# Explicit per-step schedule for the scan pipeline, a split first weight load, and single-chunk slots for the whole last group

A Trainium2 kernel in Tile, reviewed for correctness before it was run.

## The reference

~~~python
import numpy as np
def setup_inputs():
    B, S, D = (16, 2048, 1024)
    return {'x': np.random.randn(B, S, D).astype(np.float32), 'w': np.random.randn(D, D).astype(np.float32), 'decay': (0.9 * np.random.rand(D) + 0.05).astype(np.float32)}
def reference(x, w, decay):
    B, S, D = x.shape
    xw = x @ w
    out = np.zeros_like(xw)
    out[:, 0, :] = xw[:, 0, :].copy()
    for t in range(1, S):
        out[:, t, :] = decay[None, :] * out[:, t - 1, :] + xw[:, t, :]
    return out.astype(np.float32)
import numpy as _np_drawn
_drawn = setup_inputs
def setup_inputs():
    _np_drawn.random.seed(47498954)
    return _drawn()
~~~

## The kernel before

This version passed the check below.

~~~python
import dataclasses
from contextlib import ExitStack
import concourse.bass as bass
import concourse.tile as tile
from concourse import mybir
from concourse._compat import with_exitstack
from concourse.masks import make_identity
FP32 = mybir.dt.float32
BF16 = mybir.dt.bfloat16
ALU = mybir.AluOpType
def _ap(ap_obj: bass.AP, new_ap, extra_offset=0):
    return dataclasses.replace(
        ap_obj,
        ap=[list(p) for p in new_ap],
        offset=ap_obj.offset + extra_offset,
    )
@with_exitstack
def kernel_body(
    ctx: ExitStack,
    tc: tile.TileContext,
    x: bass.AP,
    w: bass.AP,
    decay: bass.AP,
    out: bass.AP,
):
    nc = tc.nc
    pin = tc.keep_in_program_order
    B, S, D = x.shape
    assert w.shape == (D, D)
    NQ = 4
    P = 32
    CQ = D // NQ
    K = CQ // P
    M = K // 2
    TL = 512
    NJ = TL // P
    NC = S // TL
    R = K // 2
    CH = D // 2
    CR = CH // NQ
    const = ctx.enter_context(tc.tile_pool(name="const", bufs=1))
    sb = ctx.enter_context(tc.tile_pool(name="sb", bufs=1))
    psp = ctx.enter_context(tc.tile_pool(name="psp", bufs=1, space=bass.MemoryType.PSUM))
    turns = {}
    def ring(pool, name, count, shape, dtype=FP32):
        i = turns[name] = turns.get(name, -1) + 1
        return pool.tile(shape, dtype, name=f"{name}{i % count}")
    def quad(q):
        return slice(q * P, (q + 1) * P)
    chunks = [(b, c * TL) for b in range(B) for c in range(NC)]
    nch = len(chunks)
    groups = [[c, c + 1] for c in range(0, nch, 2)]
    for g in groups:
        assert chunks[g[0]][0] == chunks[g[1]][0]
    dec = const.tile([128, K], FP32, name="dec")
    dec2 = psp.tile([128, 512], FP32, name="dec2")
    wsb = const.tile([128, K, K, NQ, P], BF16, name="wsb")
    wcols = wsb.rearrange("p k (h r) q i -> p k h q r i", h=2)
    def ot_tile(nj):
        return ring(sb, "ot", 4, [128, nj, CR])
    xb_of = {}
    xw_of = {}
    xt_of = {}
    def load(c, q, j0=0, j1=NJ):
        b, t0 = chunks[c]
        if c not in xb_of:
            xb_of[c] = ring(sb, "xb", 3, [128, NJ, CQ], BF16)
        pin(nc.gpsimd.dma_start(
            out=xb_of[c][quad(q), j0:j1],
            in_=_ap(x, [[D, P], [P * D, j1 - j0], [1, CQ]],
                    (b * S + t0 + j0 * P) * D + q * CQ)))
    def turn(c, j0=0, j1=NJ):
        if c not in xw_of:
            xw_of[c] = ring(sb, "xw", 2, [128, M, NJ, P, 2], BF16)
        src = xb_of[c][:, j0:j1].rearrange("p j c -> p (j c)").bitcast(FP32)
        dst = xw_of[c].rearrange("p m j i e -> p (m j i e)").bitcast(FP32)
        pin(nc.vector.transpose(
            out=dst.rearrange("p (m j i) -> p j m i", m=M, i=P)[:, j0:j1],
            in_=src.rearrange("p (j m c) -> p j m c", m=M, c=P)))
    def part(c, copy, m0, m1, j0=0, j1=NJ):
        if c not in xt_of:
            xt_of[c] = ring(sb, "xt", 5, [128, M, 2, TL], BF16)
        src = xw_of[c][:, m0:m1, j0:j1].rearrange("p m j i e -> p m e (j i)")
        pin(copy(out=xt_of[c][:, m0:m1, :, j0 * P:j1 * P], in_=src))
    def matmul(ps, n, k, xt, t0=0, t1=TL, start=0):
        pin(nc.tensor.matmul(
            out=ps[:, t0:t1],
            lhsT=wsb[:, k, n].rearrange("p q i -> p (q i)"),
            rhs=xt[:, k // 2, k % 2, t0:t1],
            start=(k == 0 and t0 == start),
            stop=(k == K - 1),
        ))
    last = {}
    class Tile:
        def __init__(self, g, n, ps, ot):
            self.b, self.t0 = chunks[g[0]]
            self.T = TL * len(g)
            self.n, self.ps, self.ot = n, ps, ot
            self.final = g == [nch - 1]
            if len(g) == 2:
                self.paired = n % R != R - 1
            else:
                self.paired = n % 2 == 0 and not (self.final and n == K - 2)
            self.so = ring(sb, "so", 4, [128, 2 * TL + 2])
            self.prev = None if self.t0 == 0 else last[n]
            if self.t0 + self.T < S:
                last[n] = const.tile([128, 1], FP32, name=f"keep{n}", bufs=2)
                self.keep = last[n]
            else:
                self.keep = None
        def decayed(self, src):
            h = ring(sb, "h", 4, [128, TL])[:, 0:self.T // 2]
            pin(nc.scalar.activation(
                out=h, in_=src, func=mybir.ActivationFunctionType.Copy,
                scale=dec[:, self.n:self.n + 1]))
            return h
        def pair(self):
            if not self.paired:
                return
            T = self.T
            self.xs = ring(sb, "xs", 3, [128, 2 * TL])[:, 0:T]
            pin(nc.scalar.copy(out=self.xs, in_=self.ps))
            g = self.decayed(self.ps[:, 0:T:2])
            if self.prev is None:
                pin(nc.gpsimd.memset(self.so[:, 1:2], 0.0))
            else:
                pin(nc.scalar.copy(out=self.so[:, 1:2], in_=self.prev))
            pin(nc.gpsimd.tensor_tensor(
                out=self.xs[:, 1:T:2], in0=g, in1=self.xs[:, 1:T:2], op=ALU.add))
        def scan(self):
            T, n, so = self.T, self.n, self.so
            if self.paired:
                pin(nc.vector.tensor_tensor_scan(
                    out=so[:, 3:T + 2:2],
                    data0=dec2[:, n:n + 1].to_broadcast([128, T // 2]),
                    data1=self.xs[:, 1:T:2],
                    initial=0.0 if self.prev is None else self.prev,
                    op0=ALU.mult,
                    op1=ALU.add,
                ))
            else:
                parts = self.ps if isinstance(self.ps, tuple) else (self.ps,)
                size = T // len(parts)
                before = 0.0 if self.prev is None else self.prev
                for i, ps in enumerate(parts):
                    t = 2 + i * size
                    pin(nc.vector.tensor_tensor_scan(
                        out=so[:, t:t + size],
                        data0=dec[:, n:n + 1].to_broadcast([128, size]),
                        data1=ps,
                        initial=before,
                        op0=ALU.mult,
                        op1=ALU.add,
                    ))
                    before = so[:, t + size - 1:t + size]
        def complete(self):
            T, so = self.T, self.so
            if self.paired:
                h = self.decayed(so[:, 1:T + 1:2])
                pin(nc.gpsimd.tensor_tensor(
                    out=so[:, 2:T + 2:2], in0=h, in1=self.xs[:, 0:T:2], op=ALU.add))
            if self.keep is not None:
                pin(nc.scalar.copy(out=self.keep, in_=so[:, T + 1:T + 2]))
        def back(self):
            T, n = self.T, self.n
            pin(nc.vector.transpose(
                out=self.ot[:, :, n % R * P:(n % R + 1) * P],
                in_=self.so[:, 2:T + 2].rearrange("p (i t) -> p i t", t=P)))
            if self.final:
                if n % 2:
                    self.store(n - 1, n + 1)
            elif n % R == R - 1:
                self.store(n + 1 - R, n + 1)
        def store(self, n0, n1):
            c0 = n0 % R * P
            size = (n1 - n0) * P
            for q in (0, 2, 1, 3):
                pin(nc.sync.dma_start(
                    out=_ap(out, [[D, P], [P * D, self.T // P], [1, size]],
                            (self.b * S + self.t0) * D + n0 // R * CH + q * CR + c0),
                    in_=self.ot[quad(q), :, c0:c0 + size]))
    room = [ot_tile(2 * NJ).rearrange("p j c -> p (j c)") for _ in range(2)]
    size = M * CH
    stage = {(0, 0): room[0][:, 0:size],
             (0, 1): room[0][:, size:size * 3 // 2].bitcast(BF16),
             (1, 0): room[1][:, 0:size // 2].bitcast(BF16),
             (1, 1): room[1][:, size // 2:size].bitcast(BF16)}
    def load_w(queue, h, e):
        for q in range(NQ):
            pin(queue.dma_start(
                out=stage[h, e][quad(q)].rearrange("p (m d) -> p m d", m=M),
                in_=_ap(w, [[2 * D, P], [2 * P * D, M], [1, CH]],
                        (q * CQ + e) * D + h * CH)))
    def settle(h, e, m, copy):
        src = stage[h, e][:, m * CH:(m + 1) * CH]
        pin(copy(out=wcols[:, 2 * m + e, h],
                 in_=src.rearrange("p (q r i) -> p q r i", q=NQ, r=R)))
    idle = const.tile([128, TL], BF16, name="idle")
    spare = ring(psp, "spare", 1, [128, TL])
    rows = const.tile([128, 2, P], FP32, name="rows")
    pin(nc.vector.memset(idle, 0.0))
    pin(nc.vector.memset(rows, 0.0))
    for _ in range(34):
        pin(nc.tensor.matmul(out=spare, lhsT=idle[:, 0:128], rhs=idle, start=True, stop=True))
    H = NJ // 2
    halves = ((0, H), (H, NJ))
    load_w(nc.sync, 0, 0)
    for q in range(NQ):
        pin(nc.sync.dma_start(
            out=rows[q * P:q * P + R],
            in_=_ap(decay, [[P, R], [CH, 2], [1, P]], q * CR)))
    for j0, j1 in halves:
        for q in range(NQ):
            load(0, q, j0, j1)
    load_w(nc.gpsimd, 0, 1)
    for j0, j1 in halves:
        for q in range(NQ):
            load(1, q, j0, j1)
    load_w(nc.gpsimd, 1, 0)
    load_w(nc.gpsimd, 1, 1)
    for q in range(NQ):
        load(2, q)
    def enter(c, j0, j1):
        turn(c, j0, j1)
        part(c, nc.vector.tensor_copy, 0, 2, j0, j1)
        part(c, nc.scalar.copy, 2, M, j0, j1)
    for e in range(2):
        for m in range(M):
            settle(0, e, m, nc.vector.tensor_copy if m < M // 2 else nc.scalar.copy)
        if e == 0:
            for j0, j1 in halves:
                enter(0, j0, j1)
    cols = const.tile([128, 2, P], FP32, name="cols")
    pin(nc.vector.transpose(out=cols, in_=rows))
    pin(nc.vector.tensor_copy(
        out=dec.rearrange("p (h r) -> p h r", h=2), in_=cols[:, :, 0:R]))
    pin(nc.vector.tensor_tensor(out=dec2[:, 0:K], in0=dec, in1=dec, op=ALU.mult))
    for j0, j1 in halves:
        enter(1, j0, j1)
    for m in range(M):
        settle(1, 0, m, nc.vector.tensor_copy)
    agenda = {}
    loads = []
    def at(step, f, *args):
        agenda.setdefault(step, []).append(lambda: f(*args))
    def turn_and_load(c):
        turn(c)
        if 2 <= c < nch - 3:
            loads.extend((c + 3, q) for q in range(NQ))
    for m in range(M):
        at(0, settle, 1, 1, m, nc.vector.tensor_copy)
    steps = {2: (3, 3, 4), 3: (4, 5, 5), 4: (7, 8, 10)}
    for gi, g in enumerate(groups):
        for l, c in enumerate(g):
            if c > 1:
                ahead = (-7, -6, -4) if l else (-11, -10, -8)
                when = steps.get(c, [gi * K + s for s in ahead])
                at(when[0], turn_and_load, c)
                at(when[1], part, c, nc.scalar.copy, 0, 2)
                at(when[2], part, c, nc.scalar.copy, 2, M)
    waiting = []
    def behind(new):
        if new is not None:
            new.pair()
        before = waiting[-1] if waiting else None
        if before is not None and before.paired:
            before.scan()
        if new is not None and not new.paired:
            new.scan()
        if before is not None:
            before.complete()
        waiting.append(new)
        if len(waiting) == 4:
            waiting.pop(0)
        for tl, lag in ((waiting[0] if len(waiting) == 3 else None, True),
                        (before, False)):
            if tl is not None and tl.paired == lag:
                tl.back()
    loads.extend((c, q) for c in (3, 4) for q in range(NQ))
    slots = [(g, n) for g in groups[:-1] for n in range(K)]
    slots += [(groups[-1], n) for n in range(R)]
    slots += [([c], n) for c in groups[-1] for n in range(R, K)]
    for step, (g, n) in enumerate(slots):
        T = TL * len(g)
        if n % R == 0:
            ot = ot_tile(NJ * len(g))
        if step == 0:
            heads = [ring(psp, "ps", 3, [128, T]) for _ in range(3)]
            firsts = [ps[:, 0:TL] for ps in heads] + [spare]
            for j0, j1 in halves:
                for k in range(0, K, 2):
                    for i in range(R):
                        matmul(firsts[i], i, k, xt_of[0], j0 * P, j1 * P)
            for k in range(1, K, 2):
                for i in range(R):
                    matmul(firsts[i], i, k, xt_of[0])
            for j0, j1 in halves:
                for i in range(2):
                    for k in range(K):
                        matmul(heads[i][:, TL:T], i, k, xt_of[1], j0 * P, j1 * P, j0 * P)
        if step < R:
            if n < 3:
                ps, second = heads[n], heads[n][:, TL:T]
            else:
                second = ring(psp, "ps", 3, [128, TL])
                ps = (spare, second)
            if n >= 2:
                for k in range(K):
                    matmul(second, n, k, xt_of[1])
        else:
            if len(g) == 2 or n % R < 3:
                ps = ring(psp, "ps", 3, [128, T])
            else:
                ps = ring(psp, "spare", 1, [128, TL])
            for k in range(K):
                for l, c in enumerate(g):
                    matmul(ps[:, l * TL:(l + 1) * TL], n, k, xt_of[c])
        behind(Tile(g, n, ps, ot))
        for f in agenda.pop(step, []):
            f()
        for _ in range(2 if len(loads) > NQ else 1):
            if loads:
                load(*loads.pop(0))
    behind(None)
    behind(None)
    assert not agenda and not loads
_INS = ['x', 'w', 'decay']
_OUTS = [((16, 2048, 1024), 'float32')]
def kernel(**inputs):
    import numpy as _np
    import concourse.bacc as _bacc
    import concourse.tile as _tile
    from concourse import mybir as _mybir
    from concourse.bass_utils import run_bass_kernel_spmd as _run
    nc = _bacc.Bacc("TRN2", target_bir_lowering=False, num_devices=1)
    arrays, args = {}, []
    for name in _INS:
        a = _np.ascontiguousarray(inputs[name])
        if a.dtype.kind in "iu":
            a = a.astype(_np.int64)
        arrays[f"in_{name}_dram"] = a
        args.append(nc.dram_tensor(f"in_{name}_dram", a.shape, _mybir.dt.from_np(a.dtype), kind="ExternalInput").ap())
    for i, (shape, dtype) in enumerate(_OUTS):
        dt = _mybir.dt.from_np(_np.dtype(dtype))
        args.append(nc.dram_tensor(f"out_{i}_dram", shape, dt, kind="ExternalOutput").ap())
    with _tile.TileContext(nc) as tc:
        kernel_body(tc, *args)
    r = _run(nc, [arrays], core_ids=[0])
    got = tuple(r.results[0][f"out_{i}_dram"] for i in range(len(_OUTS)))
    return got[0]
~~~

## The change

The change replaces the rolling `waiting` list with named deeds (pair, scan, complete, back, turn, part, settle, load). They are listed by hand for steps 0 to 8 and generated by `usual` afterwards, so that the pipeline's start can be tuned. The first quarter of `w` is loaded in two parts, half in fp32 through the sync queue and half cast to bf16 through gpsimd, so that chunk 0 can be turned sooner. The last group is processed one chunk at a time for all eight column blocks, with three of every four blocks on the paired path, except that `n == K - 2` of the final chunk is unpaired too. Each output store is issued when a `there` set shows that its blocks have been transposed back.

~~~diff
--- before.py
+++ after.py
@@ -91,17 +91,14 @@
             stop=(k == K - 1),
         ))
     last = {}
     class Tile:
-        def __init__(self, g, n, ps, ot):
+        def __init__(self, g, n, ps, ot, there):
             self.b, self.t0 = chunks[g[0]]
             self.T = TL * len(g)
-            self.n, self.ps, self.ot = n, ps, ot
+            self.n, self.ps, self.ot, self.there = n, ps, ot, there
             self.final = g == [nch - 1]
-            if len(g) == 2:
-                self.paired = n % R != R - 1
-            else:
-                self.paired = n % 2 == 0 and not (self.final and n == K - 2)
+            self.paired = n % R != R - 1 and not (self.final and n == K - 2)
             self.so = ring(sb, "so", 4, [128, 2 * TL + 2])
             self.prev = None if self.t0 == 0 else last[n]
             if self.t0 + self.T < S:
                 last[n] = const.tile([128, 1], FP32, name=f"keep{n}", bufs=2)
@@ -165,13 +162,13 @@
             T, n = self.T, self.n
             pin(nc.vector.transpose(
                 out=self.ot[:, :, n % R * P:(n % R + 1) * P],
                 in_=self.so[:, 2:T + 2].rearrange("p (i t) -> p i t", t=P)))
-            if self.final:
-                if n % 2:
-                    self.store(n - 1, n + 1)
-            elif n % R == R - 1:
-                self.store(n + 1 - R, n + 1)
+            self.there.add(n)
+            size = 2 if self.final else R
+            n0 = n // size * size
+            if self.there.issuperset(range(n0, n0 + size)):
+                self.store(n0, n0 + size)
         def store(self, n0, n1):
             c0 = n0 % R * P
             size = (n1 - n0) * P
             for q in (0, 2, 1, 3):
@@ -180,20 +177,22 @@
                             (self.b * S + self.t0) * D + n0 // R * CH + q * CR + c0),
                     in_=self.ot[quad(q), :, c0:c0 + size]))
     room = [ot_tile(2 * NJ).rearrange("p j c -> p (j c)") for _ in range(2)]
     size = M * CH
-    stage = {(0, 0): room[0][:, 0:size],
-             (0, 1): room[0][:, size:size * 3 // 2].bitcast(BF16),
-             (1, 0): room[1][:, 0:size // 2].bitcast(BF16),
-             (1, 1): room[1][:, size // 2:size].bitcast(BF16)}
-    def load_w(queue, h, e):
+    stage = {(0, 0, 0): room[0][:, 0:size // 2],
+             (0, 0, M // 2): room[0][:, size // 2:size * 3 // 4].bitcast(BF16),
+             (0, 1, 0): room[0][:, size:size * 3 // 2].bitcast(BF16),
+             (1, 0, 0): room[1][:, 0:size // 2].bitcast(BF16),
+             (1, 1, 0): room[1][:, size // 2:size].bitcast(BF16)}
+    def load_w(queue, h, e, m0=0, m1=M):
         for q in range(NQ):
             pin(queue.dma_start(
-                out=stage[h, e][quad(q)].rearrange("p (m d) -> p m d", m=M),
-                in_=_ap(w, [[2 * D, P], [2 * P * D, M], [1, CH]],
-                        (q * CQ + e) * D + h * CH)))
+                out=stage[h, e, m0][quad(q)].rearrange("p (m d) -> p m d", m=m1 - m0),
+                in_=_ap(w, [[2 * D, P], [2 * P * D, m1 - m0], [1, CH]],
+                        (q * CQ + m0 * 2 * P + e) * D + h * CH)))
     def settle(h, e, m, copy):
-        src = stage[h, e][:, m * CH:(m + 1) * CH]
+        m0 = M // 2 if (h, e) == (0, 0) and m >= M // 2 else 0
+        src = stage[h, e, m0][:, (m - m0) * CH:(m - m0 + 1) * CH]
         pin(copy(out=wcols[:, 2 * m + e, h],
                  in_=src.rearrange("p (q r i) -> p q r i", q=NQ, r=R)))
     idle = const.tile([128, TL], BF16, name="idle")
     spare = ring(psp, "spare", 1, [128, TL])
@@ -203,16 +202,17 @@
     for _ in range(34):
         pin(nc.tensor.matmul(out=spare, lhsT=idle[:, 0:128], rhs=idle, start=True, stop=True))
     H = NJ // 2
     halves = ((0, H), (H, NJ))
-    load_w(nc.sync, 0, 0)
+    load_w(nc.sync, 0, 0, 0, M // 2)
     for q in range(NQ):
         pin(nc.sync.dma_start(
             out=rows[q * P:q * P + R],
             in_=_ap(decay, [[P, R], [CH, 2], [1, P]], q * CR)))
     for j0, j1 in halves:
         for q in range(NQ):
             load(0, q, j0, j1)
+    load_w(nc.gpsimd, 0, 0, M // 2, M)
     load_w(nc.gpsimd, 0, 1)
     for j0, j1 in halves:
         for q in range(NQ):
             load(1, q, j0, j1)
@@ -223,14 +223,15 @@
     def enter(c, j0, j1):
         turn(c, j0, j1)
         part(c, nc.vector.tensor_copy, 0, 2, j0, j1)
         part(c, nc.scalar.copy, 2, M, j0, j1)
+    for m in range(2):
+        settle(0, 0, m, (nc.vector.tensor_copy, nc.scalar.copy)[m])
+    for j0, j1 in halves:
+        enter(0, j0, j1)
     for e in range(2):
-        for m in range(M):
-            settle(0, e, m, nc.vector.tensor_copy if m < M // 2 else nc.scalar.copy)
-        if e == 0:
-            for j0, j1 in halves:
-                enter(0, j0, j1)
+        for m in range(0 if e else 2, M):
+            settle(0, e, m, (nc.vector.tensor_copy, nc.scalar.copy)[m % 2])
     cols = const.tile([128, 2, P], FP32, name="cols")
     pin(nc.vector.transpose(out=cols, in_=rows))
     pin(nc.vector.tensor_copy(
         out=dec.rearrange("p (h r) -> p h r", h=2), in_=cols[:, :, 0:R]))
@@ -238,53 +239,61 @@
     for j0, j1 in halves:
         enter(1, j0, j1)
     for m in range(M):
         settle(1, 0, m, nc.vector.tensor_copy)
-    agenda = {}
-    loads = []
-    def at(step, f, *args):
-        agenda.setdefault(step, []).append(lambda: f(*args))
+    slots = [(g, n) for g in groups[:-1] for n in range(K)]
+    slots += [([c], n) for c in groups[-1] for n in range(K)]
+    tiles = []
     def turn_and_load(c):
         turn(c)
         if 2 <= c < nch - 3:
             loads.extend((c + 3, q) for q in range(NQ))
-    for m in range(M):
-        at(0, settle, 1, 1, m, nc.vector.tensor_copy)
-    steps = {2: (3, 3, 4), 3: (4, 5, 5), 4: (7, 8, 10)}
-    for gi, g in enumerate(groups):
-        for l, c in enumerate(g):
-            if c > 1:
-                ahead = (-7, -6, -4) if l else (-11, -10, -8)
-                when = steps.get(c, [gi * K + s for s in ahead])
-                at(when[0], turn_and_load, c)
-                at(when[1], part, c, nc.scalar.copy, 0, 2)
-                at(when[2], part, c, nc.scalar.copy, 2, M)
-    waiting = []
-    def behind(new):
-        if new is not None:
-            new.pair()
-        before = waiting[-1] if waiting else None
-        if before is not None and before.paired:
-            before.scan()
-        if new is not None and not new.paired:
-            new.scan()
-        if before is not None:
-            before.complete()
-        waiting.append(new)
-        if len(waiting) == 4:
-            waiting.pop(0)
-        for tl, lag in ((waiting[0] if len(waiting) == 3 else None, True),
-                        (before, False)):
-            if tl is not None and tl.paired == lag:
-                tl.back()
-    loads.extend((c, q) for c in (3, 4) for q in range(NQ))
-    slots = [(g, n) for g in groups[:-1] for n in range(K)]
-    slots += [(groups[-1], n) for n in range(R)]
-    slots += [([c], n) for c in groups[-1] for n in range(R, K)]
+    loads = [(c, q) for c in (3, 4) for q in range(NQ)]
+    deeds = {
+        "P": lambda s: tiles[s].pair(),
+        "S": lambda s: tiles[s].scan(),
+        "C": lambda s: tiles[s].complete(),
+        "B": lambda s: tiles[s].back(),
+        "T": turn_and_load,
+        "X": lambda c: part(c, nc.scalar.copy, 0, 2),
+        "Y": lambda c: part(c, nc.scalar.copy, 2, M),
+        "W": lambda m: settle(1, 1, m, nc.vector.tensor_copy),
+        "L": lambda i: load(*loads.pop(0)) if loads else None,
+    }
+    agenda = {
+        0: "P0 W0 W1 W2 W3 L L",
+        1: "P1 S0 L L",
+        2: "P2 S1 C0 L L",
+        3: "S2 S3 C1 C2 B0 B1 B3 L L",
+        4: "P4 C3 T2 X2 Y2 B2 L",
+        5: "P5 S4 C4 T3 X3 L",
+        6: "P6 S5 C5 Y3 B4 L",
+        7: "S6 S7 C6 B5 L",
+        8: "P8 C7 T4 X4 B6 B7 L",
+    }
+    later = {10: ["Y4"]}
+    for c in range(5, nch):
+        first = c // 2 * K
+        ahead = (7, 6, 4) if c % 2 else (11, 10, 8)
+        for letter, a in zip("TXY", ahead):
+            later.setdefault(first - a, []).append(f"{letter}{c}")
+    def usual(s):
+        paired = [t.paired for t in tiles]
+        do = [f"P{s}"] if paired[s] else []
+        if paired[s - 1]:
+            do.append(f"S{s - 1}")
+        if not paired[s]:
+            do.append(f"S{s}")
+        do.append(f"C{s - 1}")
+        if paired[s - 2]:
+            do.append(f"B{s - 2}")
+        if not paired[s - 1]:
+            do.append(f"B{s - 1}")
+        return do + later.get(s, []) + ["L"] * (2 if len(loads) > NQ else 1)
     for step, (g, n) in enumerate(slots):
         T = TL * len(g)
         if n % R == 0:
-            ot = ot_tile(NJ * len(g))
+            ot, there = ot_tile(NJ * len(g)), set()
         if step == 0:
             heads = [ring(psp, "ps", 3, [128, T]) for _ in range(3)]
             firsts = [ps[:, 0:TL] for ps in heads] + [spare]
             for j0, j1 in halves:
@@ -314,17 +323,15 @@
                 ps = ring(psp, "spare", 1, [128, TL])
             for k in range(K):
                 for l, c in enumerate(g):
                     matmul(ps[:, l * TL:(l + 1) * TL], n, k, xt_of[c])
-        behind(Tile(g, n, ps, ot))
-        for f in agenda.pop(step, []):
-            f()
-        for _ in range(2 if len(loads) > NQ else 1):
-            if loads:
-                load(*loads.pop(0))
-    behind(None)
-    behind(None)
-    assert not agenda and not loads
+        tiles.append(Tile(g, n, ps, ot, there))
+        for deed in agenda[step].split() if step in agenda else usual(step):
+            deeds[deed[0]](int(deed[1:] or 0))
+    end = len(slots)
+    for deed in f"C{end - 1} B{end - 1}".split():
+        deeds[deed[0]](int(deed[1:]))
+    assert not loads
 _INS = ['x', 'w', 'decay']
 _OUTS = [((16, 2048, 1024), 'float32')]
 def kernel(**inputs):
     import numpy as _np
~~~

## The check

The check is the build for the chip, then a run in the instruction-level simulator with its race detector on. The run must end, and the outputs must be finite and agree with the reference within bounds. The ways it can end:

A. it passes
B. a data race: two accesses to the same memory (SBUF, PSUM or DRAM) that nothing orders, a PSUM bank conflict among them
C. a semaphore race: a wait that different increments can meet, or an increment or clear that is not ordered with a wait and can change what the wait sees
D. deadlock or hang: instructions wait on each other for ever, whether the build finds the cycle, the simulator stops, or the run times out
E. NaN or inf turns up in an output or on the way
F. wrong values: finite, but they differ from the reference by more than the check allows
G. a read of memory that was never written or still holds another tile's data, or an access out of bounds
H. the build refuses the kernel: no space, an operand or instruction that the hardware rules do not allow, or a check of the builder such as low-precision accumulation
I. the chip stops the program with an error

## The review, before the run

Semaphores come from Tile and each engine's stream is pinned. The main risks are therefore a deed that is missing or out of order, a ring slot whose old tenant is still used after the new tenant's first write, and a wrong address.

**Deed coverage.** Steps 0 to 8 issue P for 0,1,2,4,5,6,8; S for 0 to 7; C for 0 to 7; and B for 0 to 7. `usual(9)` continues with P9, S8, C8, and `usual(10)` with P10, S9, C9, B8. Paired tiles go back at s+2 and unpaired ones at s+1. At the end, tiles 262 and 263 are unpaired. Step 262 issues S261, S262, C261, B260; step 263 issues S263, C262, B261, B262; the tail adds C263 and B263. Each deed occurs once, and each B follows its own S and C. B3 before C3 is harmless because both only read `so`.

**`so`, ring of 4.** New first write against the old tenant's last use: P4 (step 4) after B0 (3); P5 after B1 (3); P6 (6) after B2 (4); S7 (7) after B3 (3) and C3 (4); P8 after B4 (6); P9 after B5 (7); P10 after B6 (8); S11 after B7 and C7 (8). The steady state has more room.

**`xs`, ring of 3.** P4 follows C0, P5 follows C1, P6 follows C2 and P8 follows C4. Each `h` is consumed by the gpsimd add emitted right after it.

**PSUM.** `dec2`, `spare` and three two-bank `ps` slots fill eight banks. Every `ps` is read in its own step, by P or by an unpaired S. Step 3's `second` takes `heads[0]` after P0, and step 6 takes that slot after S3. In the last group `spare` is used at 251, 255, 259 and 263, each freed by that step's scan. The `start` flags are untouched; single-chunk slots start at column 0 with k=0.

**Input rings.** Initial loads (3,q) and (4,q) drain in steps 0 to 3, before T3 (step 5) and T4 (step 8). Loads of c+3 are queued by T of c, so an `xb` slot is always free in program order. `usual` counts `loads` before T extends the list, which could starve the queue. Walking it: (5,3) is issued at step 7 and T5 is at 9; (6,3) at 10 and T6 at 13; (7,3) at 12 and T7 at 17; (8,3) at 14 and T8 at 21. After that it runs four loads per four steps and is empty before the end. `xw`: T4 follows Y2, T5 follows Y3 (6), T6 follows Y4 (10). `xt`: X5 (10) follows chunk 0's last matmul (7), and X63 (242) follows chunk 58's (239). Y3 (6) precedes step 8, and Y4 (10) precedes step 16.

**Split weights.** Slices are 0:1024 fp32, 1024:1536 as 1024 bf16, and 2048:3072 as 2048 bf16, with no overlap. The row offset `(q * CQ + m0 * 2 * P + e) * D` matches block m0. `settle` uses `(m - m0) * CH`. The two loops cover (0,0) m=0..3 and (0,1) m=0..3. `room` readers finish before B10's predecessor B8 (step 10) and B12 (step 14) write `ot0` and `ot1`.

**Stores.** Each half gets a new `there`. With B0 B1 B3 B2 the set fills at B2, so all four blocks are stored once. In the final chunk the pairs fire at n=1,3,5,7.

**State and numerics.** `prev = last[n]` is read before `last[n]` is replaced. C248 (step 249) writes the keep that P256 reads. The two-step recurrence at T=512 uses the same strides as before, and `so[:, 2:T + 2]` is fully written. bf16 weight rounding now happens in the DMA for two blocks, as it already did for others.

The least trusted place is the hand-written `agenda` for steps 3 to 8, where a B moved past its slot's next tenant would deadlock. The counts above clear it.

Chances: A 93%, B 1%, C 0.5%, D 2%, E 0.5%, F 1%, G 1%, H 0.8%, I 0.2%.
Forecast: A

## The result

The version passed the check.

## An earlier try

An earlier version of this change read memory that it had not written, or went out of bounds:

~~~text
RuntimeError: Attempt to read data for sbuf tensor ot2_187 (id: 20) accessed memory that's partially uninitialized
~~~

From that version to this one:

~~~diff
--- before.py
+++ after.py
@@ -92,10 +92,10 @@
         ))
     last = {}
     class Tile:
-        def __init__(self, g, n, ps, ot):
+        def __init__(self, g, n, ps, ot, there):
             self.b, self.t0 = chunks[g[0]]
             self.T = TL * len(g)
-            self.n, self.ps, self.ot = n, ps, ot
+            self.n, self.ps, self.ot, self.there = n, ps, ot, there
             self.final = g == [nch - 1]
             self.paired = n % R != R - 1 and not (self.final and n == K - 2)
             self.so = ring(sb, "so", 4, [128, 2 * TL + 2])
@@ -163,11 +163,11 @@
             pin(nc.vector.transpose(
                 out=self.ot[:, :, n % R * P:(n % R + 1) * P],
                 in_=self.so[:, 2:T + 2].rearrange("p (i t) -> p i t", t=P)))
-            if self.final:
-                if n % 2:
-                    self.store(n - 1, n + 1)
-            elif n % R == R - 1:
-                self.store(n + 1 - R, n + 1)
+            self.there.add(n)
+            size = 2 if self.final else R
+            n0 = n // size * size
+            if self.there.issuperset(range(n0, n0 + size)):
+                self.store(n0, n0 + size)
         def store(self, n0, n1):
             c0 = n0 % R * P
             size = (n1 - n0) * P
@@ -270,13 +270,12 @@
         7: "S6 S7 C6 B5 L",
         8: "P8 C7 T4 X4 B6 B7 L",
     }
-    later = {}
-    for c in range(4, nch):
+    later = {10: ["Y4"]}
+    for c in range(5, nch):
         first = c // 2 * K
         ahead = (7, 6, 4) if c % 2 else (11, 10, 8)
         for letter, a in zip("TXY", ahead):
-            if c > 4 or letter == "Y":
-                later.setdefault(first - a, []).append(f"{letter}{c}")
+            later.setdefault(first - a, []).append(f"{letter}{c}")
     def usual(s):
         paired = [t.paired for t in tiles]
         do = [f"P{s}"] if paired[s] else []
@@ -293,7 +292,7 @@
     for step, (g, n) in enumerate(slots):
         T = TL * len(g)
         if n % R == 0:
-            ot = ot_tile(NJ * len(g))
+            ot, there = ot_tile(NJ * len(g)), set()
         if step == 0:
             heads = [ring(psp, "ps", 3, [128, T]) for _ in range(3)]
             firsts = [ps[:, 0:TL] for ps in heads] + [spare]
@@ -325,7 +324,7 @@
             for k in range(K):
                 for l, c in enumerate(g):
                     matmul(ps[:, l * TL:(l + 1) * TL], n, k, xt_of[c])
-        tiles.append(Tile(g, n, ps, ot))
+        tiles.append(Tile(g, n, ps, ot, there))
         for deed in agenda[step].split() if step in agenda else usual(step):
             deeds[deed[0]](int(deed[1:] or 0))
     end = len(slots)
~~~

## Why

The version holds because the hand-written steps keep every producer ahead of its consumer, and because the store no longer relies on the order of the transposes. The earlier try decides that second point.

**The output store.** Step 3 of the agenda is `S2 S3 C1 C2 B0 B1 B3 L L`, and `B2` comes only in step 4. Tile 3's transpose is therefore emitted before tile 2's.

In the earlier try the agenda was the same, but `back` stored as soon as `n % R == R - 1`. B3 then emitted `store(0, 4)`, which reads columns 0:128 of the `ot` tile. Columns 64:96 belong to n=2 and were still unwritten.

The ring count agrees with the message. The two `room` tiles take `ot0` and `ot1`, so the first output tile is `ot2`, and the tool reported `ot2_187` as "partially uninitialized". The new test, `self.there.issuperset(range(n0, n0 + size))`, fires at B2, after all four blocks. Each half gets its own set from `ot, there = ot_tile(NJ * len(g)), set()`.

Elsewhere the old test would have been sound. `usual` emits `B{s - 2}` before `B{s - 1}`, and steps 6 to 8 issue B4, B5, B6, B7 in order.

**The entry Y4.** Chunk 4 has `first` = 16, so the earlier loop put Y4 at 16 - 8 = 8. Step 8 is in `agenda`, so `usual(8)` is never called and that entry would never have been issued. The upper half of chunk 4's `xt` tile would have stayed unwritten until the matmuls of step 16 read it.

The earlier run stopped at `ot2` and did not show this, and no run with the store alone repaired is shown. The line `later = {10: ["Y4"]}` places it in a step that `usual` serves. From c=5 on the earliest generated entry is T5 at step 9, so nothing else falls into 0 to 8. The new `assert not loads` would not catch a lost entry.

**Ring slots.** `so` has four slots. P4 in step 4 follows B0 in step 3, P6 follows B2 in step 4, and S7 follows C3 in step 4. Placing B0 after S4 would close a cycle: P4's first write of `so` waits for B0, S4 waits for P4, and B0 stands behind S4 in VectorE's pinned stream. `xs` has three slots: P4 follows C0, and P8 follows C4.

**PSUM.** In step 3 `second` takes the slot of `heads[0]`, which P0 has read; step 6 takes it again after S3. `dec2`, `spare` and three two-bank `ps` slots make eight banks.

**Split weights.** The bf16 half of stage (0, 0) goes through `load_w(nc.gpsimd, 0, 0, M // 2, M)`. The Trainium skill, on the DMA page, allows a casting DMA only from GpSimd, so leaving that half on `nc.sync` would have broken a rule. The offset term `m0 * 2 * P` moves the source by 128 rows, and `settle` subtracts the same m0. Dropping either would give wrong weights or a wrong slice.

**Last group.** C248 in step 249 writes the carry that P256 reads. Tile 262 is unpaired through `n == K - 2`, so step 263 and the tail finish every tile.

The evidence does not settle which of these slips the check would have reported, apart from the store. It also shows no timing.

## On a chip

The pass does not show whether the new start is faster on a chip, and no timing is shown. VectorE work may overlap GpSimd adds that read SBUF; the Trainium skill's SBUF page says the two engines share a port pair under an exclusive lock, which a VectorE instruction needs in a 2-port mode or with two SBUF inputs. Each scan here has one tensor input in SBUF and one in PSUM, so how much the lock matters depends on modes that nothing here shows.

## The review in hindsight

The forecast was right. The deciding step was "With B0 B1 B3 B2 the set fills at B2, so all four blocks are stored once", which is exactly where the earlier try failed. The review also placed Y4 at step 10, ahead of step 16, which closes the entry that the earlier try would have lost.

There are small flaws. The clause "each B follows its own S and C" is false for tile 3, as the next sentence of the review concedes: B3 is in step 3 and C3 in step 4. The phrase "B10's predecessor B8" is muddled; B8 is simply the first writer of `ot0` after the weights.

The least trusted place was well chosen, steps 3 to 8 of the agenda, but the risk named there was only deadlock. The failure that an earlier form of this change met on those same lines was a read of unwritten memory.

## What to carry to other kernels

When a rolling schedule is replaced by a hand-written one, look for actions that fire on "the last index" and check that the last index still comes last; a completion set is safer than an index test. Where a table overrides a generator for some steps, check that no generated entry falls into an overridden step, since it can vanish without an error from the schedule itself. Then count each ring's first write against the old tenant's last use across the seam between the two.
